# A change to a kernel

A Trainium2 kernel in Tile. Each change is traced through the code before it is run; then its result is given, and at the end why.

## The inputs

From the reference program:

~~~python
D_MODEL = 1024
BATCH = 1
SEQ = 512
DEPTH = 1
GRID_W = 64
CTX_LEN = 256
RMS_EPS = 1e-6
SSD_HEAD_DIM = 64
SSD_WIDTH = D_MODEL
SSD_HEADS = SSD_WIDTH // SSD_HEAD_DIM
SSD_GROUPS = 2
SSD_STATE = 128
SSD_CONV = 3
SSD_CHUNK = 128
SSD_XBC = SSD_WIDTH + 2 * SSD_GROUPS * SSD_STATE
POOL_WINDOWS = (2, 4, 8, 16)
POOL_WIDTH = D_MODEL // 2
POOL_GROUP_DIM = POOL_WIDTH // len(POOL_WINDOWS)
NA_HEAD_DIM = 64
NA_WIDTH = D_MODEL // 2
NA_HEADS = NA_WIDTH // NA_HEAD_DIM
NA_KH = 8
NA_KW = 16
MIX_WIDTH = SSD_WIDTH + POOL_WIDTH + NA_WIDTH
IN_WIDTH = SSD_WIDTH + SSD_XBC + 2 * SSD_HEADS + POOL_WIDTH + 3 * NA_WIDTH
PEER_HEADS = 8
PEER_NKEYS = 128
PEER_EXPERTS = PEER_NKEYS * PEER_NKEYS
PEER_QDIM = 256
PEER_TOPK = 16
PEER_BLOCK = 128
kernel_name = 'hybrid_ssd_pool_natten_peer_dit'
_drawn_inputs = setup_inputs
def setup_inputs(seed: int = 0) -> dict:
    key = jax.random.key(seed)
    ks = jax.random.split(key, 24)
    L, D = DEPTH, D_MODEL
    nrm = lambda k, shape, s: jax.random.normal(k, shape, jnp.float32) * s
    dt0 = jnp.exp(jax.random.uniform(ks[9], (L, 2, SSD_HEADS), jnp.float32, math.log(1e-3), math.log(1e-1)))
    dt_bias = dt0 + jnp.log(-jnp.expm1(-dt0))
    return {
        'x': nrm(ks[0], (BATCH, SEQ, D), 1.0),
        'c': nrm(ks[1], (BATCH, D), 1.0),
        'ctx': nrm(ks[2], (BATCH, CTX_LEN, D), 1.0),
        'c_ctx': nrm(ks[3], (D,), 0.5),
        'ada_w': nrm(ks[4], (L, D, 6 * D), 0.5 * D ** -0.5),
        'ada_b': nrm(ks[5], (L, 6 * D), 0.01),
        'norm1_g': 1.0 + nrm(ks[6], (L, D), 0.01),
        'w_in': nrm(ks[7], (L, D, IN_WIDTH), D ** -0.5),
        'conv_w': nrm(ks[8], (L, SSD_CONV, SSD_XBC), SSD_CONV ** -0.5),
        'conv_b': nrm(ks[10], (L, SSD_XBC), 0.01),
        'a_log': jnp.log(jax.random.uniform(ks[11], (L, 2, SSD_HEADS), jnp.float32, 1.0, 16.0)),
        'dt_bias': dt_bias,
        'd_skip': 1.0 + nrm(ks[12], (L, SSD_HEADS), 0.1),
        'ssd_norm_g': 1.0 + nrm(ks[13], (L, SSD_WIDTH), 0.01),
        'pool_w': nrm(ks[14], (L, len(POOL_WINDOWS), POOL_GROUP_DIM, POOL_GROUP_DIM), POOL_GROUP_DIM ** -0.5),
        'pool_scale': 1.0 + nrm(ks[15], (L, POOL_WIDTH), 0.1),
        'na_rpb': nrm(ks[16], (L, NA_HEADS, 2 * NA_KH - 1, 2 * NA_KW - 1), 0.02),
        'w_out': nrm(ks[17], (L, MIX_WIDTH, D), MIX_WIDTH ** -0.5),
        'norm2_g': 1.0 + nrm(ks[18], (L, D), 0.01),
        'peer_wq': nrm(ks[19], (L, D, PEER_HEADS * PEER_QDIM), D ** -0.5),
        'peer_keys': nrm(ks[20], (L, PEER_HEADS, 2, PEER_NKEYS, PEER_QDIM // 2), (PEER_QDIM // 2) ** -0.5),
        'peer_u': nrm(ks[21], (L, PEER_EXPERTS, D), D ** -0.5),
        'peer_v': nrm(ks[22], (L, PEER_EXPERTS, D), PEER_TOPK ** -0.5),
        'final_g': 1.0 + nrm(ks[23], (D,), 0.01),
    }
def setup_inputs(seed=0):
    import zlib
    import numpy as np
    out = dict(_drawn_inputs(seed))
    spreads = {}
    factors = {'ctx': 3.932,
     'c_ctx': 3.865,
     'ada_b': 5.026,
     'norm1_g': 8.0,
     'conv_b': 64.0,
     'd_skip': 47.216,
     'ssd_norm_g': 64.0,
     'pool_scale': 3.921,
     'na_rpb': 64.0,
     'norm2_g': 64.0,
     'final_g': 34.655}
    for name, (base, spread) in spreads.items():
        noise = np.random.default_rng([zlib.crc32(name.encode()), seed]).standard_normal(out[name].shape)
        drawn = base * np.exp(spread * noise) if base else spread * noise
        out[name] = __import__('jax').numpy.asarray(drawn.astype(out[name].dtype))
    for name, factor in factors.items():
        out[name] = (out[name] * factor).astype(out[name].dtype)
    return out
~~~

## The kernel

This version passes the check below. Parts that the changes do not touch are left out, as marked.

~~~python
import numpy as np
from contextlib import ExitStack
import concourse.bass as bass
import concourse.tile as tile
from concourse import mybir
F32 = mybir.dt.float32
F32R = mybir.dt.float32r
F16 = mybir.dt.float16
I32 = mybir.dt.int32
U32 = mybir.dt.uint32
AF = mybir.ActivationFunctionType
ALU = mybir.AluOpType
AX = mybir.AxisListType
PSUM = bass.MemoryType.PSUM
P = 128
D = 1024
KB = D // P
SEQ = 512
CTX = 256
NTOK = SEQ + CTX
NX = SEQ // P
NT = NTOK // P
NH = 16
HD = 64
XBC0, DT0, PL0, Q0, K0, V0 = 1024, 2560, 2592, 3104, 3616, 4128
EPS = 1e-6
NEG = -3.0e38
MASKED = -1.0e30
TD = 384
TQ = 32
NQ = TD // TQ
GSCALE = 32768.0
WINDOWS = (2, 4, 8, 16)
KCOL = (0, 8, 24, 32)
KVAR = (0, 1, 1, 2)
C_ID, C_U, C_L, C_SU, C_SL, C_ONE, C_SEL = 0, 128, 256, 384, 512, 640, 768
NCST = C_SEL + 4 * 128
# ... lines 38 to 50 left out
def _poolcnt():
    t = np.arange(SEQ)
    out = np.zeros((4, SEQ), np.float32)
    for i, w in enumerate(WINDOWS):
        lo = np.clip(t - w // 2, 0, SEQ - 1)
        hi = np.clip(t + w - w // 2 - 1, 0, SEQ - 1)
        out[i] = 1.0 / (hi - lo + 1)
    return np.ascontiguousarray(np.broadcast_to(out.reshape(1, 4 * SEQ), (P, 4 * SEQ)))
def layout(i):
    f = {k: np.asarray(v) for k, v in i.items()}
    A = {}
# ... lines 62 to 84 left out
    A["rowv"] = np.broadcast_to(rows[None], (P, 80))
    A["rowg"] = np.broadcast_to(np.concatenate([f["norm2_g"][0], f["final_g"]])[None], (P, 2048))
    A["w_in"] = f["w_in"][0]
    wd = np.zeros((D, P), np.float32)
# ... lines 89 to 111 left out
SHAPES = {
    "x": (SEQ, D), "ctx": (CTX, D), "cc": (P, KB * 32), "ada_w": (D, 6 * D), "ada_b": (P, 1536),
    "colv": (P, 76), "rowv": (P, 80), "rowg": (P, 2048), "w_in": (D, 4640), "w_dt": (D, P),
    "w_out": (2048, D), "peer_wq": (D, 2048), "keys": (P, 2048), "pool_w": (P, 512),
    "nabias": (8, 3, P, 256), "peer_ut": (P, P, 8, P), "peer_uv": (P * P, 2 * D),
    "cst": (P, NCST), "pcnt": (P, 4 * SEQ),
}
NAHEAD = 52
AHEAD = [a for a in range(128) if a * NAHEAD % 128 < NAHEAD]
def build(tc, A, out, dbg=None):
    nc = tc.nc
    V, S, G, PE = nc.vector, nc.scalar, nc.gpsimd, nc.tensor
    dbg = dbg or {}
    def dump(name, ap):
        if name in dbg:
            nc.sync.dma_start(dbg[name], ap)
    class Pools:
        def __init__(self):
            self.st = ExitStack()
        def sb(self, name, bufs=1, side="left"):
            with tc.using_default_side(side):
                return self.st.enter_context(tc.tile_pool(name=name, bufs=bufs))
        def ps(self, name, bufs=1, side="left"):
            with tc.using_default_side(side):
                return self.st.enter_context(tc.tile_pool(name=name, bufs=bufs, space=PSUM))
        def close(self):
            self.st.close()
    def split(hi, lo, full, eng=None):
        S.activation(hi, full, AF.Copy)
        (eng or V).tensor_tensor(lo, full, hi.bitcast(F32), ALU.subtract)
    def mm3(ps, ah, al, bh, bl, start, stop):
        PE.matmul(ps, ah, bh, start=start, stop=False)
        PE.matmul(ps, ah, bl, start=False, stop=False)
        PE.matmul(ps, al, bh, start=False, stop=stop)
    def wstream(pools, tag, nraw, nspl, side):
        wr = pools.sb("wraw" + tag, bufs=nraw, side=side)
        ws = pools.sb("wspl" + tag, bufs=nspl, side=side)
        def load(src):
            raw = wr.tile([P, 1024], F32, name="wraw")
            nc.sync.dma_start(raw if len(src.shape) == 2 else raw.rearrange("p (k c) -> p k c", k=src.shape[1]), src)
            return raw
        def spl(raw, nk, eng=None):
            h = ws.tile([P, 1024], F32R, name="wh")
            l = ws.tile([P, 1024], F32R, name="wl")
            split(h, l, raw, eng)
            return h.rearrange("p (k c) -> p k c", k=nk), l.rearrange("p (k c) -> p k c", k=nk)
        return load, spl
    def kpc(src):
        return src.rearrange("(k p) c -> p k c", p=P)
    root = Pools()
    pers = root.sb("pers")
    cc = pers.tile([P, KB, 32], F32, name="cc")
    nc.sync.dma_start(cc, A["cc"].rearrange("p (k c) -> p k c", k=KB))
    cst = pers.tile([P, NCST], F32, name="cst")
    nc.scalar.dma_start(cst, A["cst"])
    ident = cst[:, C_ID:C_ID + P]
    U_in, L_in = cst[:, C_U:C_U + P], cst[:, C_L:C_L + P]
    SU, SL, ONE = cst[:, C_SU:C_SU + P], cst[:, C_SL:C_SL + P], cst[:, C_ONE:C_ONE + P]
    colv = pers.tile([P, 76], F32, name="colv")
    nc.scalar.dma_start(colv, A["colv"])
    rowv = pers.tile([P, 80], F32, name="rowv")
# ... lines 173 to 175 left out
    epsc = pers.tile([P, 1], F32, name="epsc")
    V.memset(epsc, EPS)
    mod = pers.tile([P, 2, 512], F32, name="mod")
    sc1T = pers.tile([P, 2, KB], F32, name="sc1T")
    sh1T = pers.tile([P, 2, KB], F32, name="sh1T")
    sc2T = pers.tile([P, KB], F32, name="sc2T")
    sh2T = pers.tile([P, KB], F32, name="sh2T")
# ... lines 183 to 185 left out
    mix_d = tc.dram_tile([16, P, SEQ], F32, name="mix_d")
    h_d = tc.dram_tile([SEQ, D], F32, name="h_d")
    gd_d = tc.dram_tile([NQ, P, P, TQ], F32, name="gd_d")
    act_d = tc.dram_tile([len(AHEAD), P, TD], F32, name="act_d")
    def rstd_of(pool, ssq, n, width):
        std = pool.tile([P, n], F32, name="std")
        S.activation(std, ssq, AF.Sqrt, bias=epsc, scale=1.0 / width)
        r = pool.tile([P, n], F32, name="rstd")
        V.reciprocal(r, std)
        return r
    nap = Pools()
    na1 = nap.sb("na1")
    kT = na1.tile([P, 4, NTOK], F32, name="kT")
    qT = na1.tile([P, 4, SEQ], F32, name="qT")
    vc = na1.tile([P, 2, 512], F32, name="vc")
    ssdp = Pools()
    si = ssdp.sb("ssdin", side="right")
    xsn = si.tile([P, NT, D], F32, name="xsn")
    Bn = si.tile([P, NT, 256], F32, name="Bn")
    BT = si.tile([P, 2, 770], F32, name="BT")
    CT = si.tile([P, 2, SEQ], F32, name="CT")
    dtn = si.tile([P, 2, NT, NH], F32, name="dtn")
    an = si.tile([P, 2, NT, NH], F32, name="an")
    gp = Pools()
    up = gp.sb("uT", side="right")
    uh = up.tile([P, KB, SEQ], F32R, name="uh")
    ul = up.tile([P, KB, SEQ], F32R, name="ul")
    wload, wspl = wstream(gp, "G", 4, 2, "right")
    psG = gp.ps("psG", bufs=6)
    psT = gp.ps("psT", bufs=2)
    ucp = Pools()
    upc = ucp.sb("uTc")
    uch = upc.tile([P, KB, CTX], F32R, name="uch")
    ucl = upc.tile([P, KB, CTX], F32R, name="ucl")
    ap_ = Pools()
    a1 = ap_.sb("a1")
    def ada_bank(bank, pool):
        adab = pool.tile([P, 512], F32, name="adab")
        nc.scalar.dma_start(adab, A["ada_b"][:, bank * 512:(bank + 1) * 512])
        ps = psG.tile([P, 512], F32, name="acc")
# ... lines 226 to 233 left out
        m = pool.tile([P, 512], F32, name="mod0") if bank == 0 else mod[:, bank - 1, :]
        V.tensor_tensor(m, ps, adab, ALU.add)
        pt = psT.tile([P, 4, P], F32, name="pt")
# ... lines 237 to 239 left out
    def jm(ap):
        return ap.rearrange("p (j m) -> p j m", j=2)
    xin = a1.tile([P, NT, D], F32, name="xin")
    ssq = a1.tile([P, NT], F32, name="ssq")
    for t in range(NT):
        src = A["x"][t * P:(t + 1) * P, :] if t < NX else A["ctx"][(t - NX) * P:(t - NX + 1) * P, :]
        nc.scalar.dma_start(xin[:, t, :], src)
    for t in range(NT):
        junk = a1.tile([P, D], F32, name="junk")
        S.activation(junk, xin[:, t, :], AF.Square, accum_out=ssq[:, t:t + 1])
    rs1 = rstd_of(a1, ssq, NT, D)
    for t in range(NT):
        V.tensor_scalar(xin[:, t, :], xin[:, t, :], rs1[:, t:t + 1], None, ALU.mult)
# ... lines 253 to 256 left out
    for cond, t0, n in ((0, 0, NX), (1, NX, NT - NX)):
        for kb in range(KB):
            pt = psT.tile([P, 4, P], F32, name="pt")
            for j in range(n):
                PE.transpose(pt[:, j, :], xin[:, t0 + j, kb * P:(kb + 1) * P], ident)
            uf = a1.tile([P, 512], F32, name="uf", bufs=2)
# ... lines 263 to 265 left out
            if cond == 0:
                split(uh[:, kb, :], ul[:, kb, :], uf)
            else:
                split(uch[:, kb, :], ucl[:, kb, :], uf[:, :w])
    for nm, ap in (("uh", uh), ("ul", ul), ("uch", uch), ("ucl", ucl)):
        dump(nm, ap.bitcast(F32))
    ap_.close()
    def projT(src, with_ctx=True):
        h, l = wspl(wload(kpc(src)), KB)
        px = psG.tile([P, 512], F32, name="acc")
        pc = psG.tile([P, 512], F32, name="acc") if with_ctx else None
# ... lines 277 to 288 left out
    def projN(c0, nt):
        accs = [psG.tile([P, 512], F32, name="acc") for _ in range(nt)]
        for kk in range(4):
# ... lines 292 to 294 left out
            for t in range(nt):
                for k2 in range(2):
                    k = kk * 2 + k2
                    ah_, al_, tx = (uh, ul, t) if t < NX else (uch, ucl, t - NX)
                    mm3(accs[t], ah_[:, k, tx * P:(tx + 1) * P], al_[:, k, tx * P:(tx + 1) * P],
                        h[:, k2, :], l[:, k2, :], k == 0, k == KB - 1)
        return accs
    cvp = Pools()
    tp = cvp.sb("tmpC", bufs=2, side="right")
    px, pc = projT(A["w_dt"])
    dts = tp.tile([P, NTOK], F32, name="dts", bufs=1)
    S.activation(dts[:, :SEQ], px, AF.Copy)
    S.activation(dts[:, SEQ:], pc[:, :CTX], AF.Copy)
    dtx = tp.tile([P, 2, NT, NH], F32, name="dtx", bufs=1)
    def dir_bc(ap, n):
        return ap.rearrange("p (d h) -> p d h", d=2).unsqueeze(2).broadcast_to([P, 2, n, NH])
    for t0, n in ((0, NX), (NX, NT - NX)):
        pt = psT.tile([P, 4, P], F32, name="pt")
# ... lines 313 to 317 left out
    t1, t2, t3 = (tp.tile([P, 2 * NT * NH], F32, name=nm, bufs=1) for nm in ("sp1", "sp2", "sp3"))
    V.scalar_tensor_tensor(t1, sx, -1.0, sx, ALU.mult, ALU.max)
    S.activation(t1, t1, AF.Exp, scale=-1.0)
# ... lines 321 to 329 left out
    ah = tp.tile([P, 32], F32, name="ah", bufs=1)
# ... lines 331 to 335 left out
    for i in range(2):
        xp = tp.tile([P, 772], F32, name=f"xp{i}", bufs=1)
# ... lines 338 to 340 left out
    for cb in range(12):
# ... lines 342 to 345 left out
        c1 = tp.tile([P, 770], F32, name="c1")
# ... lines 347 to 352 left out
        sT = tp.tile([P, 770], F32, name="sT") if cb < 8 else BT[:, cb - 8, :]
        S.activation(sT, c1, AF.Silu)
        dst = xsn[:, :, cb * P:(cb + 1) * P] if cb < 8 else Bn[:, :, (cb - 8) * P:(cb - 7) * P]
        pt = psT.tile([P, 4, P], F32, name="pt")
        for j in range(4):
            PE.transpose(pt[:, j, :], sT[:, j * P:(j + 1) * P], ident)
        V.tensor_copy(dst[:, 0:4, :], pt)
        pt = psT.tile([P, 4, P], F32, name="pt")
# ... lines 361 to 365 left out
    dump("CT", CT)
    cvp.close()
    for b in range(4):
        px, pc = projT(A["w_in"][:, K0 + b * P:K0 + (b + 1) * P])
        S.activation(kT[:, b, :SEQ], px, AF.Copy)
        S.activation(kT[:, b, SEQ:], pc[:, :CTX], AF.Copy)
    kvp = Pools()
    tv = kvp.sb("tmpV", bufs=2, side="right")
    for t, acc in enumerate(projN(V0, NT)):
        if t < NX:
            vt = tv.tile([P, 512], F32, name="vt")
            V.tensor_copy(vt, acc)
            nc.scalar.dma_start(v_d[t * P:(t + 1) * P, :], vt)
        else:
            V.tensor_copy(vc[:, t - NX, :], acc)
    ucp.close()
    plp = Pools()
    pl1 = plp.sb("pl1")
    pl2 = plp.sb("pl2", bufs=2)
    def ada_rest():
        for r in ada_bank(1, pl1):
            if r is not None:
                V.tensor_copy(jm(sh2T), r[:, 2:4, :, 0])
            yield
        for r in ada_bank(2, pl1):
            if r is not None:
                V.scalar_tensor_tensor(jm(sc2T), r[:, 0:2, :, 0], 1.0, jm(n2g), ALU.add, ALU.mult)
            yield
    ada = ada_rest()
    pend = []
    pw = pl1.tile([P, 4, P], F32, name="pw")
    nc.scalar.dma_start(pw, A["pool_w"].rearrange("p (w t) -> p w t", w=4))
    LP = SEQ + 16
    def pool_out(b, src, dst):
        pp = psG.tile([P, 512], F32, name="acc")
        PE.matmul(pp, pw[:, b, :], src[:, 8:520], start=True, stop=True)
        S.activation(dst[:, 8:520], pp, AF.Copy, scale=pscale[:, b:b + 1])
        nc.scalar.dma_start(mix_d[8 + b], dst[:, 8:520])
    for b in range(4):
        pcnt = pl2.tile([P, SEQ], F32, name="pcnt")
# ... lines 406 to 408 left out
        pl = pl2.tile([P, LP], F32, name="pl")
# ... lines 410 to 412 left out
        a, bb = pl2.tile([P, LP], F32, name="pa"), pl2.tile([P, LP], F32, name="pb")
# ... lines 414 to 422 left out
        if len(pend) > 1:
            pool_out(*pend.pop(0))
    for b in range(4):
        px, _ = projT(A["w_in"][:, Q0 + b * P:Q0 + (b + 1) * P], False)
        next(ada, None)
        if pend and b:
            pool_out(*pend.pop(0))
        V.tensor_scalar(qT[:, b, :].rearrange("p (g r c) -> p r g c", g=4, c=16),
                        px.rearrange("p (r g c) -> p r g c", g=4, c=16), HD ** -0.5, None, ALU.mult)
    for half in range(2):
        for t, acc in enumerate(projN(half * 512, NX)):
            zt = tv.tile([P, 512], F32, name="zt")
# ... lines 435 to 438 left out
    dump("mod", mod)
    plp.close()
    kvp.close()
    gp.close()
    natp = Pools()
    nat = natp.sb("na2", bufs=2)
    mixN = natp.sb("na3").tile([P, 4, SEQ], F32, name="mixN")
    mp = Pools()
    m1 = mp.sb("m1", side="right")
    m2 = mp.sb("m2", bufs=2, side="right")
    psM = mp.ps("psM", bufs=3)
    psT = mp.ps("psT2", bufs=2)
    psY = mp.ps("psY", bufs=1)
    HC = NT * NH
    af = an[:, 0].rearrange("p t h -> p (t h)")
    ab = an[:, 1].rearrange("p t h -> p (t h)")
    def decay(mask, mov, nm):
        ps = psM.tile([P, 512], F32, name="mm")
        PE.matmul(ps[:, :HC], mask, mov, start=True, stop=True)
        d = m1.tile([P, NT, NH], F32, name=nm)
        S.activation(d.rearrange("p t h -> p (t h)"), ps[:, :HC], AF.Exp)
        return d
# ... lines 461 to 465 left out
    def hbc(ap):
        return ap.unsqueeze(2).broadcast_to([P, ap.shape[1], HD])
    def hv(ap):
        return ap.rearrange("p (h q) -> p h q", q=HD)
    def step(prev, c, w, to, nxt):
        xd = m2.tile([P, D], F32, name="xd")
# ... lines 472 to 474 left out
        for g in range(2):
            gs = slice(g * 512, (g + 1) * 512)
            ps = psM.tile([P, 512], F32, name="mm")
            PE.matmul(ps, Bn[:, c, g * P:(g + 1) * P], xd[:, gs], start=True, stop=True)
            if prev is None:
                S.activation(nxt[:, gs], ps, AF.Copy)
            else:
                V.tensor_tensor(nxt[:, gs], nxt[:, gs], ps, ALU.add)
    SB = m1.tile([P, 4, D], F32, name="SB")
    state = {}
    def ssd_ctx():
        sa = m2.tile([P, D], F32, name="sfw")
        step(None, 5, enB, toB, sa)
        step(sa, 4, enB, toB, SB[:, 3, :])
        sf = m2.tile([P, D], F32, name="sfw")
        step(None, 4, enF, toF, sf)
        state["f"] = m2.tile([P, D], F32, name="sfw")
        step(sf, 5, enF, toF, state["f"])
        for c in (3, 2, 1):
            step(SB[:, c, :], c, enB, toB, SB[:, c - 1, :])
    def hb(ap):
        return ap.unsqueeze(2).broadcast_to([P, 4, P])
    def mb(ap):
        return ap.unsqueeze(1).broadcast_to([P, 4, P])
    def ssd_chunk(c):
        sf = state["f"]
        ct = slice(c * P, (c + 1) * P)
        cbU, cbL = [], []
        for g in range(2):
            ps = psM.tile([P, 512], F32, name="mm")
            PE.matmul(ps[:, :P], BT[:, g, ct], CT[:, g, ct], start=True, stop=True)
            u_ = m2.tile([P, P], F32, name=f"cbU{g}")
            l_ = m2.tile([P, P], F32, name=f"cbL{g}")
# ... lines 508 to 511 left out
        y = m2.tile([P, D], F32, name="y")
        G.tensor_tensor(hv(y), hv(xsn[:, c, :]), hbc(rowv[:, 64:80]), ALU.mult)
        zt = m2.tile([P, D], F32, name="ztl", bufs=1)
        nc.sync.dma_start(zt, zs_d[ct, :])
        for g in range(2):
            gs = slice(g * 512, (g + 1) * 512)
            yd = psY.tile([P, 512], F32, name=f"yd{g}")
            for hq in range(2):
                h0 = g * 8 + hq * 4
                hs = slice(h0, h0 + 4)
                mf = m2.tile([P, 4, P], F32, name="mf")
                G.tensor_tensor(mf, mb(U_in), hb(an[:, 0, c, hs]), ALU.mult)
                mbk = m2.tile([P, 4, P], F32, name="mbk")
                G.tensor_tensor(mbk, mb(L_in), hb(an[:, 1, c, hs]), ALU.mult)
                ps = psM.tile([P, 512], F32, name="mm")
                PE.matmul(ps, SU, mf.rearrange("p a b -> p (a b)"), start=True, stop=False)
                PE.matmul(ps, SL, mbk.rearrange("p a b -> p (a b)"), start=False, stop=True)
                ee = m2.tile([P, 4, P], F32, name="ee")
                S.activation(ee.rearrange("p a b -> p (a b)"), ps, AF.Exp)
                t1 = m2.tile([P, 4, P], F32, name="t1")
                t2 = m2.tile([P, 4, P], F32, name="t2")
                G.tensor_tensor(t1, mb(cbU[g]), hb(dtn[:, 0, c, hs]), ALU.mult)
                G.tensor_tensor(t2, mb(cbL[g]), hb(dtn[:, 1, c, hs]), ALU.mult)
                V.tensor_tensor(t1, t1, t2, ALU.add)
                V.tensor_tensor(t1, t1, ee, ALU.mult)
# ... lines 537 to 540 left out
            for st, dec in ((sf, inF), (SB[:, c, :], inB)):
                ps = psM.tile([P, 512], F32, name="mm")
                PE.matmul(ps, CT[:, g, ct], st[:, gs], start=True, stop=True)
                tmp = m2.tile([P, 512], F32, name="ytmp")
# ... lines 545 to 547 left out
        if c < 3:
            state["f"] = m2.tile([P, D], F32, name="sfw")
            step(sf, c, enF, toF, state["f"])
        if "yraw" in dbg:
            nc.sync.dma_start(dbg["yraw"][ct, :], y)
        V.tensor_tensor(y, y, zt, ALU.mult)
        sq = m2.tile([P, 1], F32, name="ysq")
        S.activation(zt, y, AF.Square, accum_out=sq)
        rs = rstd_of(m2, sq, 1, D)
        V.tensor_scalar(y, y, rs, None, ALU.mult)
        for q4 in range(2):
            b4 = slice(q4 * 4, q4 * 4 + 4)
            pt = psT.tile([P, 4, P], F32, name="pt")
            for j in range(4):
                b = q4 * 4 + j
                PE.transpose(pt[:, j, :], y[:, b * P:(b + 1) * P], ident)
            ft = m2.tile([P, 4, P], F32, name="ft")
            V.tensor_tensor(ft, pt, sng[:, b4].unsqueeze(2).broadcast_to([P, 4, P]), ALU.mult)
            nc.scalar.dma_start(mix_d[b4, :, ct].rearrange("b p t -> p b t"), ft)
    def attention(g):
        vl = nat.tile([P, 2, 512], F32, name="vl")
        vsrc = v_d.rearrange("(r c) d -> r c d", c=64)
        for hf in range(2):
            for r in range(4):
                nc.sync.dma_start(vl[r * 32:(r + 1) * 32, hf, :], vsrc[hf * 4 + r, KCOL[g]:KCOL[g] + 32, :])
        for hp in range(4):
            po = psY.tile([P, P], F32, name="po")
            for hh in range(2):
                h = hp * 2 + hh
                hr = slice(64 * hh, 64 * hh + 64)
                nb = nat.tile([P, 256], F32, name="nb", bufs=3)
                nc.sync.dma_start(nb, A["nabias"][h, KVAR[g]])
                sps = psM.tile([P, 512], F32, name="mm")
                lq = qT[hr, hp, g * P:(g + 1) * P]
# ... lines 582 to 585 left out
                pr = nat.tile([P, 512], F32, name="pr", bufs=3)
                mx = nat.tile([P, 4], F32, name="mx", bufs=3)
# ... lines 588 to 590 left out
                sm = nat.tile([P, 4], F32, name="sm", bufs=3)
                S.activation(pr[:, 0:256], pr[:, 0:256], AF.Exp, bias=mx[:, 2:3], accum_out=sm[:, 0:1])
                S.activation(pr[:, 256:512], sps[:, 256:512], AF.Exp, bias=mx[:, 2:3], accum_out=sm[:, 1:2])
                V.tensor_tensor(sm[:, 2:3], sm[:, 0:1], sm[:, 1:2], ALU.add)
                V.reciprocal(sm[:, 3:4], sm[:, 2:3])
                V.tensor_scalar(pr, pr, sm[:, 3:4], None, ALU.mult)
                pt = psT.tile([P, 4, P], F32, name="pt")
                for j in range(4):
                    PE.transpose(pt[:, j, :], pr[:, j * P:(j + 1) * P], ident)
                pT = nat.tile([P, 4, P], F32, name="pT", bufs=3)
                S.activation(pT, pt, AF.Copy)
                for j in range(4):
                    vv = vl[:, j, h * 64:(h + 1) * 64] if j < 2 else vc[:, j - 2, h * 64:(h + 1) * 64]
                    PE.matmul(po[64 * hh:64 * hh + 64, :], vv, pT[:, j, :], start=j == 0, stop=j == 3)
            S.activation(mixN[:, hp, :].rearrange("p (r c) -> p r c", c=64)[:, :, g * 16:(g + 1) * 16],
# ... lines 606 to 611 left out
    for b in range(4):
        nc.scalar.dma_start(mix_d[12 + b], mixN[:, b, :])
    natp.close()
    nap.close()
    wop = Pools()
    wload, wspl = wstream(wop, "O", 4, 3, "left")
    mxp = Pools()
    mxb = mxp.sb("mixB")
    mBh = mxb.tile([P, 8, SEQ], F32R, name="mBh")
    mBl = mxb.tile([P, 8, SEQ], F32R, name="mBl")
# ... lines 622 to 625 left out
    ssd_chunk(3)
    mp.close()
    ssdp.close()
    dump("mBh", mBh.bitcast(F32))
    dump("mBl", mBl.bitcast(F32))
    rp = Pools()
    r1 = rp.sb("r1", side="right")
    u2h = r1.tile([P, KB, SEQ], F32R, name="u2h")
    u2l = r1.tile([P, KB, SEQ], F32R, name="u2l")
    u2G = r1.tile([P, D], F32, name="u2G")
    idxG = r1.tile([P, P], I32, name="idxG")
    gG = r1.tile([P, P], F32, name="gG")
    psUp = rp.ps("psU", bufs=2)
    op = Pools()
    o1 = op.sb("o1", side="right")
    psO = op.ps("psO", bufs=4)
    psT = op.ps("psT3", bufs=2)
    mAh = o1.tile([P, 8, SEQ], F32R, name="mAh")
    mAl = o1.tile([P, 8, SEQ], F32R, name="mAl")
    for t in range(NX):
        ts_ = slice(t * P, (t + 1) * P)
        raw = wload(mix_d[0:8, :, ts_].rearrange("k p t -> p k t"))
        split(mAh[:, :, ts_], mAl[:, :, ts_], raw.rearrange("p (k t) -> p k t", k=8))
    dump("mAh", mAh.bitcast(F32))
    dump("mAl", mAl.bitcast(F32))
    h = o1.tile([P, NX, D], F32, name="h")
    for t in range(NX):
        nc.scalar.dma_start(h[:, t, :], A["x"][t * P:(t + 1) * P, :])
    def row_bc(dst, ps_of, bank, j0):
        for j in range(2):
            ps = ps_of()
            PE.matmul(ps, cst[:, C_SEL + (j0 + j) * P:C_SEL + (j0 + j + 1) * P], mod[:, bank - 1, :],
                      start=True, stop=True)
            S.activation(dst[:, j * 512:(j + 1) * 512], ps, AF.Copy)
    def psu():
        return psUp.tile([P, 512], F32, name="pu")
    g1r = o1.tile([P, D], F32, name="g1r")
    row_bc(g1r, psu, 1, 0)
    for half in range(2):
        hs = slice(half * 512, (half + 1) * 512)
        accs = [psO.tile([P, 512], F32, name="acc") for _ in range(NX)]
        for oi, kk in enumerate((4, 5, 6, 7, 0, 1, 2, 3)):
            hh_, ll_ = wspl(wload(kpc(A["w_out"][kk * 256:(kk + 1) * 256, hs])), 2)
            for t in range(NX):
                for k2 in range(2):
                    k = kk * 2 + k2
                    mh, ml, kx = (mAh, mAl, k) if k < 8 else (mBh, mBl, k - 8)
                    mm3(accs[t], mh[:, kx, t * P:(t + 1) * P], ml[:, kx, t * P:(t + 1) * P],
                        hh_[:, k2, :], ll_[:, k2, :], oi == 0 and k2 == 0, oi == 7 and k2 == 1)
        for t in range(NX):
            tmp = o1.tile([P, 512], F32, name="otmp", bufs=2)
            V.tensor_tensor(tmp, accs[t], g1r[:, hs], ALU.mult)
            G.tensor_tensor(h[:, t, hs], h[:, t, hs], tmp, ALU.add)
    mxp.close()
    wop.close()
    wop = Pools()
    wload, wspl = wstream(wop, "E", 7, 4, "left")
    dump("h", h)
    for t in range(NX):
        nc.scalar.dma_start(h_d[t * P:(t + 1) * P, :], h[:, t, :])
    def u_block(uhh, ull):
        pu = psu()
        for k in range(KB):
            mm3(pu[:, :TD], uhh[:, k, :], ull[:, k, :], u2h[:, k, 0:TD], u2l[:, k, 0:TD], k == 0, k == KB - 1)
        return pu
    def ahead_steps(depth):
        n = len(AHEAD)
        raw, spl = {}, {}
        for i in range(n):
            for m in range(i, n if depth() else i + 1):
                if m not in raw and m <= i + 2 * depth():
                    raw[m] = wload(A["peer_ut"][AHEAD[m]])
                if m not in spl and m <= i + depth():
                    spl[m] = wspl(raw[m], KB, G)
            pu = u_block(*spl.pop(i))
            act = u1.tile([P, TD], F32, name="act0")
            S.activation(act, pu[:, :TD], AF.Gelu)
            nc.scalar.dma_start(act_d[i], act)
            yield
    u_depth = [0]
    ahead = ahead_steps(lambda: u_depth[0])
    o2p = Pools()
    o2 = o2p.sb("o2", side="right")
    ssq = o2.tile([P, NX], F32, name="ssq2")
    junk = o2.tile([P, D], F32, name="junk2")
    for t in range(NX):
        S.activation(junk, h[:, t, :], AF.Square, accum_out=ssq[:, t:t + 1])
    rs2 = rstd_of(o2, ssq, NX, D)
    for t in range(NX):
        V.tensor_scalar(h[:, t, :], h[:, t, :], rs2[:, t:t + 1], None, ALU.mult)
    for kb in range(KB):
        pt = psT.tile([P, 4, P], F32, name="pt")
        for t in range(NX):
            PE.transpose(pt[:, t, :], h[:, t, kb * P:(kb + 1) * P], ident)
        uf = o2.tile([P, 512], F32, name="uf2", bufs=2)
        V.tensor_scalar(uf, pt.rearrange("p a b -> p (a b)"), sc2T[:, kb:kb + 1], sh2T[:, kb:kb + 1], ALU.mult, ALU.add)
        split(u2h[:, kb, :], u2l[:, kb, :], uf)
    n2row = o2.tile([P, D], F32, name="n2row")
    nc.scalar.dma_start(n2row, A["rowg"][:, 0:D])
    bcr = o2.tile([P, D], F32, name="bcr")
    row_bc(bcr, psu, 2, 0)
    G.tensor_tensor(bcr, bcr, n2row, ALU.mult)
    G.tensor_tensor(bcr, bcr, n2row, ALU.add)
    G.tensor_tensor(u2G, h[:, 3, :], bcr, ALU.mult)
    bcr2 = o2.tile([P, D], F32, name="bcr2")
    row_bc(bcr2, psu, 1, 2)
    G.tensor_tensor(u2G, u2G, bcr2, ALU.add)
    dump("u2h", u2h.bitcast(F32))
    dump("u2G", u2G)
    o2p.close()
    op.close()
    tkp = Pools()
    tk = tkp.sb("tk1", side="right")
    tkps = Pools()
    psT = tkps.ps("psT4", bufs=1)
    u1p = Pools()
    u1 = u1p.sb("u1", bufs=3, side="right")
    scp = Pools()
    sc1 = scp.sb("sc1", side="right")
    sc2 = scp.sb("sc2", bufs=2, side="right")
    iota16 = tk.tile([P, 16, P], F16, name="iota16")
    G.iota(iota16, pattern=[[1, 16], [0, P]], base=0, channel_multiplier=0, allow_small_or_imprecise_dtypes=True)
    iotaA = tk.tile([P, P, 8], F16, name="iotaA")
    G.iota(iotaA, pattern=[[1, P], [0, 8]], base=0, channel_multiplier=0, allow_small_or_imprecise_dtypes=True)
    cds = [sc1.tile([P, 136], F32, name=f"cand{i}") for i in range(2)]
    for cd in cds:
        G.memset(cd, NEG)
    vv_ = [sc1.tile([P, 8, 2, 16], F32, name=f"v{t}") for t in range(NX)]
    ix_ = [tk.tile([P, 8, 2, 16], U32, name=f"ix{t}") for t in range(NX)]
    i1T = tk.tile([P, TD], F16, name="i1T")
    i2T = tk.tile([P, TD], F16, name="i2T")
    ghT = tk.tile([P, TD], F16, name="ghT")
    glT = tk.tile([P, TD], F16, name="glT")
    def top16(v, ix, s, n):
        s2 = sc2.tile([P, n], F32, name=f"s{n}")
        V.max(v[:, 0:8], s)
        V.max_index(ix[:, 0:8], v[:, 0:8], s)
        V.match_replace(s2, v[:, 0:8], s, NEG)
        V.max(v[:, 8:16], s2)
        V.max_index(ix[:, 8:16], v[:, 8:16], s2)
    ts_a = [tk.tile([P, 8, 16], F32, name=f"ts{t}") for t in range(NX)]
    pos_a = [tk.tile([P, 8, 16], U32, name=f"pos{t}") for t in range(NX)]
    def scores(hi, pq):
        keys = sc1.tile([P, P], F32, name="keys", bufs=2)
        nc.scalar.dma_start(keys, A["keys"][:, hi * P:(hi + 1) * P])
        qk = sc1.tile([P, 512], F32, name="qk", bufs=2)
        S.activation(qk, pq, AF.Copy)
        ps = psO.tile([P, 512], F32, name="acc")
        for t in range(NX):
            PE.matmul(ps[:, t * P:(t + 1) * P], qk[:, t * P:(t + 1) * P], keys, start=True, stop=True)
        sc = sc1.tile([P, NX, P], F32, name="sc", bufs=3)
        S.activation(sc, ps.rearrange("p (t k) -> p t k", t=NX), AF.Copy)
        if "sc" in dbg:
            nc.sync.dma_start(dbg["sc"][:, :, hi, :], sc)
        hh, i = hi // 2, hi % 2
        for t in range(NX):
# ... lines 782 to 803 left out
    for hi in range(16):
        hh_, ll_ = wspl(wload(kpc(A["peer_wq"][:, hi * P:(hi + 1) * P])), KB, G)
        pq = psO.tile([P, 512], F32, name="acc")
        for k in range(KB):
            mm3(pq, hh_[:, k, :], ll_[:, k, :], u2h[:, k, :], u2l[:, k, :], k == 0, k == KB - 1)
        if pend is not None:
            scores(*pend)
# ... lines 811 to 814 left out
    scores(*pend)
    scp.close()
    order.close()
    order = ExitStack()
    order.enter_context(tc.manual_schedule())
    u_depth[0] = 2
    gdp = Pools()
    tk2 = gdp.sb("tk2", bufs=2, side="right")
    slots = {}
    def route(t):
        ix, ts, pos = ix_[t], ts_a[t], pos_a[t]
        g = tk2.tile([P, 16, 8], F32, name="g")
        e = tk2.tile([P, 8, 16], F32, name="e")
        V.tensor_tensor(e, ts, ts[:, :, 0:1].broadcast_to([P, 8, 16]), ALU.subtract)
        S.activation(e, e, AF.Exp)
        es = tk2.tile([P, 8], F32, name="es")
# ... lines 831 to 834 left out
        pf = tk2.tile([P, 16, 8], F32, name="pf")
        V.tensor_copy(pf, pi)
        a4i = tk2.tile([P, 16, 8], I32, name="a4i")
        V.tensor_scalar(a4i, pi, 4, None, ALU.logical_shift_right)
        a15i = tk2.tile([P, 16, 8], I32, name="a15i")
        V.tensor_scalar(a15i, pi, 15, None, ALU.bitwise_and)
        j1 = tk2.tile([P, 16, 8], F16, name="j1")
        V.scalar_tensor_tensor(j1, pf, -120.0, a4i, ALU.add, ALU.max)
        j2 = tk2.tile([P, 16, 8], F16, name="j2")
# ... lines 844 to 846 left out
        for i, jj in ((0, j1), (1, j2)):
            it = tk2.tile([P, 16, 8], F16, name="it")
            V.tensor_copy(it, ix[:, :, i, :].bitcast(I32).rearrange("p h j -> p j h"))
            eq = tk2.tile([P, 16, P], F16, name="eq", bufs=1)
            V.tensor_tensor(eq, iota16, jj.rearrange("p k h -> p (k h)").unsqueeze(1).broadcast_to([P, 16, P]), ALU.is_equal)
            eqv = eq.rearrange("p j (k h) -> p j k h", h=8)
            V.tensor_tensor(eqv, eqv, it.unsqueeze(2).broadcast_to([P, 16, 16, 8]), ALU.mult)
            for w in (8, 4, 2):
                V.tensor_tensor(eq[:, 0:w, :], eq[:, 0:w, :], eq[:, w:2 * w, :], ALU.add)
            r = tk2.tile([P, P], F32, name=f"ri{i}")
            V.tensor_tensor(r, eq[:, 0, :], eq[:, 1, :], ALU.add)
            res.append(r)
            if i == 0:
                yield
        g = g.rearrange("p k h -> p (k h)")
        if "idx" in dbg:
            for nm, ap in (("i1", res[0]), ("i2", res[1]), ("g", g)):
                nc.sync.dma_start(dbg["idx"][nm][t * P:(t + 1) * P, :], ap)
        slots[t] = (res[0], res[1], g)
        yield
    gs2 = gdp.sb("gd2", bufs=2, side="right")
    psD = gdp.ps("psD", bufs=4)
    def slots_T(t):
        pt = psT.tile([P, 4, P], F32, name="pt")
        for j, s in enumerate(slots[t]):
            PE.transpose(pt[:, j, :], s, ident)
        ts_ = slice(t * P, (t + 1) * P)
        S.activation(i1T[:, ts_], pt[:, 0, :], AF.Copy)
        S.activation(i2T[:, ts_], pt[:, 1, :], AF.Copy)
        S.activation(ghT[:, ts_], pt[:, 2, :], AF.Copy, scale=GSCALE)
        V.scalar_tensor_tensor(glT[:, ts_], pt[:, 2, :], GSCALE, ghT[:, ts_], ALU.mult, ALU.subtract)
    def weights_T(t, nxt):
        for q8 in range(16):
            if q8 % 4 == 0:
                stg = gs2.tile([P, P, TQ], F32, name="stg")
            ts_ = slice(t * P + q8 * 8, t * P + q8 * 8 + 8)
            def tb(ap):
                return ap[:, ts_].unsqueeze(1).broadcast_to([P, P, 8])
            ob = gs2.tile([P, P, 8], F16, name="ob", bufs=3)
            V.tensor_tensor(ob, iotaA, tb(i2T), ALU.is_equal)
            oa = gs2.tile([P, P, 8], F16, name="oa", bufs=1)
            V.tensor_tensor(oa, iotaA, tb(i1T), ALU.is_equal)
            oh = gs2.tile([P, P, 8], F16, name="oh", bufs=3)
            V.tensor_tensor(oh, oa, tb(ghT), ALU.mult)
            ol = gs2.tile([P, P, 8], F16, name="ol", bufs=3)
            V.tensor_tensor(ol, oa, tb(glT), ALU.mult)
            for q4 in range(2):
                ps = psD.tile([P, 4, P], F32, name="gdps")
                for j in range(4):
                    tt = q4 * 4 + j
                    PE.matmul(ps[:, j, :], ob[:, :, tt], oh[:, :, tt], start=True, stop=False)
                    PE.matmul(ps[:, j, :], ob[:, :, tt], ol[:, :, tt], start=False, stop=True)
                t0 = q8 % 4 * 8 + q4 * 4
                S.activation(stg[:, :, t0:t0 + 4].rearrange("p a t -> p t a"), ps, AF.Copy, scale=1.0 / GSCALE)
            if q8 % 4 == 2:
                next(nxt, None)
            if q8 in (1, 2, 4, 6, 7, 9, 10, 12, 14):
                next(ahead, None)
            if q8 == 13 and t < 2:
                slots_T(t + 1)
            if q8 % 4 == 3:
                nc.scalar.dma_start(gd_d[t * 4 + q8 // 4], stg)
    def go_ahead(n):
        for _ in range(n):
            next(ahead, None)
    go_ahead(4)
    for _ in route(0):
        pass
    go_ahead(4)
    slots_T(0)
    for t in range(3):
        nxt = route(t + 1)
        weights_T(t, nxt)
        for _ in nxt:
            pass
        if t == 2:
            V.tensor_copy(gG, slots[3][2])
            V.scalar_tensor_tensor(idxG, slots[3][0], 128.0, slots[3][1], ALU.mult, ALU.add)
    for _ in ahead:
        pass
    order.close()
    gdp.close()
    tkps.close()
    u1p.close()
    tkp.close()
    ep = Pools()
    e1 = ep.sb("e1", side="right")
    esp = Pools()
    ex = esp.sb("ex", bufs=2)
    gl = esp.sb("gl", bufs=6)
    gt = esp.sb("gt", bufs=5, side="right")
    psV = ep.ps("psV", bufs=1)
    accT = [[psV.tile([P, 512], F32, name=f"pv{t}{hf}") for hf in range(2)] for t in range(3)]
    accG = e1.tile([P, D], F32, name="accG")
    G.memset(accG, 0.0)
    actG = e1.tile([P, P], F32, name="actG")
    wG = e1.tile([P, P], F32, name="wG")
    rows, ld, sp, ac, ww, gq, gw = {}, {}, {}, {}, {}, {}, {}
    def e_gather(k):
        rows[k] = gt.tile([P, 2 * D], F32, name="row")
        G.indirect_dma_start(out=rows[k], out_offset=None, in_=A["peer_uv"],
                             in_offset=bass.IndirectOffsetOnAxis(ap=idxG[:, k:k + 1], axis=0))
    def e_dot(k):
        row = rows[k]
        V.tensor_tensor_reduce(row[:, 0:D], row[:, 0:D], u2G, 1.0, 0.0, ALU.mult, ALU.add, actG[:, k:k + 1])
        S.activation(actG[:, k:k + 1], actG[:, k:k + 1], AF.Gelu)
        V.tensor_tensor(wG[:, k:k + 1], actG[:, k:k + 1], gG[:, k:k + 1], ALU.mult)
    def e_acc(k):
        row = rows.pop(k)
        S.activation(row[:, D:2 * D], row[:, D:2 * D], AF.Copy, scale=wG[:, k:k + 1])
        G.tensor_tensor(accG, accG, row[:, D:2 * D], ALU.add)
    def e_load(a):
        if a in AHEAD:
            x = gl.tile([P, TD], F32, name="acl")
            nc.sync.dma_start(x, act_d[AHEAD.index(a)])
        else:
            x = wload(A["peer_ut"][a])
        ld[a] = (x, wload(A["peer_uv"][a * P:(a + 1) * P, D:2 * D]))
    def e_weights(a):
        if a % 4 == 0:
            gq[0] = gl.tile([P, NQ, 4 * TQ], F32, name="gd", bufs=3)
            nc.sync.dma_start(gq[0], gd_d[:, :, a:a + 4, :].rearrange("q b a t -> b q (a t)"))
        gd = gq[0][:, :, a % 4 * TQ:(a % 4 + 1) * TQ]
        gw[a] = gd
    def e_split_u(a):
        if a not in AHEAD:
            sp[a, 0] = wspl(ld[a][0], KB)
    def e_split_v(a):
        sp[a, 1] = wspl(ld[a][1], 2)
    def e_u(a):
        if a in AHEAD:
            ac[a] = ld[a][0]
            return
        pu = u_block(*sp.pop((a, 0)))
        ac[a] = ex.tile([P, TD], F32, name="act")
        S.activation(ac[a], pu[:, :TD], AF.Gelu)
    def e_w(a):
        x = ac.pop(a)
        xq = x.rearrange("p (q t) -> p q t", q=NQ)
        V.tensor_tensor(xq, xq, gw.pop(a), ALU.mult)
        wh = ex.tile([P, TD], F32R, name="wwh")
        wl = ex.tile([P, TD], F32R, name="wwl")
        split(wh, wl, x)
        ww[a] = (wh, wl)
    def e_v(a):
        wh, wl = ww.pop(a)
        vh, vl = sp.pop((a, 1))
        for t in range(3):
            for hf in range(2):
                mm3(accT[t][hf], wh[:, t * P:(t + 1) * P], wl[:, t * P:(t + 1) * P], vh[:, hf, :], vl[:, hf, :],
                    a == 0, a == P - 1)
    def within(f, i):
        if 0 <= i < P:
            f(i)
    with tc.manual_schedule():
        for i in range(-4, P + 1):
            within(e_load, i + 4)
            within(e_gather, i + 4)
            within(e_weights, i + 2)
            within(e_dot, i)
            within(e_split_u, i + 2)
            within(e_split_v, i + 1)
            within(e_u, i + 1)
            within(e_w, i + 1)
            within(e_acc, i)
            within(e_v, i)
    esp.close()
    wop.close()
    fp = Pools()
    f1 = fp.sb("f1")
    g2r = f1.tile([P, D], F32, name="g2r")
    row_bc(g2r, psu, 2, 2)
    fgr = f1.tile([P, D], F32, name="fgr")
    nc.scalar.dma_start(fgr, A["rowg"][:, D:2 * D])
    hx = f1.tile([P, NX, D], F32, name="hx")
    for t in range(NX):
        nc.sync.dma_start(hx[:, t, :], h_d[t * P:(t + 1) * P, :])
    fsq = f1.tile([P, NX], F32, name="fsq")
    for t in range(NX):
        ft = f1.tile([P, D], F32, name="ft", bufs=2)
        for hf in range(2):
            hs = slice(hf * 512, (hf + 1) * 512)
            src = accT[t][hf] if t < 3 else accG[:, hs]
            if "peer" in dbg:
                V.tensor_copy(ft[:, hs], src)
                nc.sync.dma_start(dbg["peer"][t * P:(t + 1) * P, hs], ft[:, hs])
            V.tensor_tensor(ft[:, hs], src, g2r[:, hs], ALU.mult)
        V.tensor_tensor(ft, ft, hx[:, t, :], ALU.add)
        sqj = f1.tile([P, D], F32, name="sqj")
        S.activation(sqj, ft, AF.Square, accum_out=fsq[:, t:t + 1])
        r = rstd_of(f1, fsq[:, t:t + 1], 1, D)
        V.scalar_tensor_tensor(ft, ft, r, fgr, ALU.mult, ALU.mult)
        nc.sync.dma_start(out[t * P:(t + 1) * P, :], ft)
    fp.close()
    ep.close()
    rp.close()
    root.close()
def kernel(**inputs):
    import concourse.bacc as _bacc
    from concourse.bass_utils import run_bass_kernel_spmd as _run
    arrays = layout(inputs)
    nc = _bacc.Bacc("TRN2", target_bir_lowering=False, num_devices=1)
    A = {n: nc.dram_tensor("in_" + n, SHAPES[n], F32, kind="ExternalInput").ap() for n in SHAPES}
    out = nc.dram_tensor("out_0", (SEQ, D), F32, kind="ExternalOutput").ap()
    with tile.TileContext(nc) as tc:
        build(tc, A, out)
    r = _run(nc, [{"in_" + n: arrays[n] for n in SHAPES}], core_ids=[0])
    return r.results[0]["out_0"].reshape(1, SEQ, D)
~~~

## The check

Each version is built for the chip and then run in the instruction-level simulator with its race detector on. The run must end, and the outputs must be finite and agree with the reference within bounds. A version can fail by a data race, a semaphore race, a deadlock, NaN or inf, wrong values, a read of memory that it has not written, or a refusal by the build. The simulator fills memory that was never written with NaN and refuses most reads of bytes that still belong to an earlier tile. Tile gives a tile its slot at its first write; tiles of one tag take their slots in the order in which the code first writes them, while other ready work may be reordered; a deadlock over slots is found when the kernel is built.

## Change 1, to the kernel above

~~~diff
--- before.py
+++ after.py
@@ -934,9 +934,13 @@
     esp = Pools()
     ex = esp.sb("ex", bufs=2)
     gl = esp.sb("gl", bufs=6)
-    gt = esp.sb("gt", bufs=5, side="right")
+    gt = esp.sb("gt", bufs=4, side="right")
     psV = ep.ps("psV", bufs=1)
     accT = [[psV.tile([P, 512], F32, name=f"pv{t}{hf}") for hf in range(2)] for t in range(3)]
+    g2r = e1.tile([P, D], F32, name="g2r")
+    fgr = e1.tile([P, D], F32, name="fgr")
+    hx = e1.tile([P, NX, D], F32, name="hx")
+    fsq = e1.tile([P, 2 * NX], F32, name="fsq")
     accG = e1.tile([P, D], F32, name="accG")
     G.memset(accG, 0.0)
     actG = e1.tile([P, P], F32, name="actG")
@@ -964,7 +968,7 @@
         ld[a] = (x, wload(A["peer_uv"][a * P:(a + 1) * P, D:2 * D]))
     def e_weights(a):
         if a % 4 == 0:
-            gq[0] = gl.tile([P, NQ, 4 * TQ], F32, name="gd", bufs=3)
+            gq[0] = gl.tile([P, NQ, 4 * TQ], F32, name="gd", bufs=2)
             nc.sync.dma_start(gq[0], gd_d[:, :, a:a + 4, :].rearrange("q b a t -> b q (a t)"))
         gd = gq[0][:, :, a % 4 * TQ:(a % 4 + 1) * TQ]
         gw[a] = gd
@@ -984,20 +988,43 @@
         x = ac.pop(a)
         xq = x.rearrange("p (q t) -> p q t", q=NQ)
         V.tensor_tensor(xq, xq, gw.pop(a), ALU.mult)
-        wh = ex.tile([P, TD], F32R, name="wwh")
-        wl = ex.tile([P, TD], F32R, name="wwl")
+        wh = ex.tile([P, TD], F32R, name="wwh", bufs=3)
+        wl = ex.tile([P, TD], F32R, name="wwl", bufs=3)
         split(wh, wl, x)
         ww[a] = (wh, wl)
-    def e_v(a):
-        wh, wl = ww.pop(a)
-        vh, vl = sp.pop((a, 1))
-        for t in range(3):
-            for hf in range(2):
-                mm3(accT[t][hf], wh[:, t * P:(t + 1) * P], wl[:, t * P:(t + 1) * P], vh[:, hf, :], vl[:, hf, :],
-                    a == 0, a == P - 1)
+    def e_v(a, t):
+        wh, wl = ww[a]
+        vh, vl = sp[a, 1]
+        for hf in range(2):
+            mm3(accT[t][hf], wh[:, t * P:(t + 1) * P], wl[:, t * P:(t + 1) * P], vh[:, hf, :], vl[:, hf, :],
+                a == 0, a == P - 1)
+    def f_load():
+        nc.sync.dma_start(fgr, A["rowg"][:, D:2 * D])
+        for t in (3, 0, 1, 2):
+            nc.sync.dma_start(hx[:, t, :], h_d[t * P:(t + 1) * P, :])
+        row_bc(g2r, psu, 2, 2)
+    def final(t):
+        ft = hx[:, t, :]
+        sqj = fx.tile([P, D], F32, name="sqj")
+        for hf in range(2):
+            hs = slice(hf * 512, (hf + 1) * 512)
+            src = accT[t][hf] if t < 3 else accG[:, hs]
+            if "peer" in dbg:
+                V.tensor_copy(sqj[:, hs], src)
+                nc.sync.dma_start(dbg["peer"][t * P:(t + 1) * P, hs], sqj[:, hs])
+            V.tensor_tensor(sqj[:, hs], src, g2r[:, hs], ALU.mult)
+            V.tensor_tensor(ft[:, hs], sqj[:, hs], ft[:, hs], ALU.add)
+            S.activation(sqj[:, hs], ft[:, hs], AF.Square, accum_out=fsq[:, 2 * t + hf:2 * t + hf + 1])
+        V.tensor_tensor(fsq[:, 2 * t:2 * t + 1], fsq[:, 2 * t:2 * t + 1], fsq[:, 2 * t + 1:2 * t + 2], ALU.add)
+        r = rstd_of(fx, fsq[:, 2 * t:2 * t + 1], 1, D)
+        for hf in range(2):
+            hs = slice(hf * 512, (hf + 1) * 512)
+            V.scalar_tensor_tensor(ft[:, hs], ft[:, hs], r, fgr[:, hs], ALU.mult, ALU.mult)
+            nc.sync.dma_start(out[t * P:(t + 1) * P, hs], ft[:, hs])
     def within(f, i):
         if 0 <= i < P:
             f(i)
+    LAST = 3
     with tc.manual_schedule():
         for i in range(-4, P + 1):
             within(e_load, i + 4)
@@ -1009,36 +1036,21 @@
             within(e_u, i + 1)
             within(e_w, i + 1)
             within(e_acc, i)
-            within(e_v, i)
+            if 0 <= i < P - LAST:
+                for t in range(3):
+                    e_v(i, t)
+                del ww[i], sp[i, 1]
+            if i == 100:
+                f_load()
+        fx = esp.sb("fx", bufs=1)
+        final(3)
+        for t in range(3):
+            for a in range(P - LAST, P):
+                e_v(a, t)
+            final(t)
     esp.close()
+    ep.close()
     wop.close()
-    fp = Pools()
-    f1 = fp.sb("f1")
-    g2r = f1.tile([P, D], F32, name="g2r")
-    row_bc(g2r, psu, 2, 2)
-    fgr = f1.tile([P, D], F32, name="fgr")
-    nc.scalar.dma_start(fgr, A["rowg"][:, D:2 * D])
-    hx = f1.tile([P, NX, D], F32, name="hx")
-    for t in range(NX):
-        nc.sync.dma_start(hx[:, t, :], h_d[t * P:(t + 1) * P, :])
-    fsq = f1.tile([P, NX], F32, name="fsq")
-    for t in range(NX):
-        ft = f1.tile([P, D], F32, name="ft", bufs=2)
-        for hf in range(2):
-            hs = slice(hf * 512, (hf + 1) * 512)
-            src = accT[t][hf] if t < 3 else accG[:, hs]
-            if "peer" in dbg:
-                V.tensor_copy(ft[:, hs], src)
-                nc.sync.dma_start(dbg["peer"][t * P:(t + 1) * P, hs], ft[:, hs])
-            V.tensor_tensor(ft[:, hs], src, g2r[:, hs], ALU.mult)
-        V.tensor_tensor(ft, ft, hx[:, t, :], ALU.add)
-        sqj = f1.tile([P, D], F32, name="sqj")
-        S.activation(sqj, ft, AF.Square, accum_out=fsq[:, t:t + 1])
-        r = rstd_of(f1, fsq[:, t:t + 1], 1, D)
-        V.scalar_tensor_tensor(ft, ft, r, fgr, ALU.mult, ALU.mult)
-        nc.sync.dma_start(out[t * P:(t + 1) * P, :], ft)
-    fp.close()
-    ep.close()
     rp.close()
     root.close()
 def kernel(**inputs):
~~~

### Trace

1. Hunks in order.
   - Pools: `gt` goes from `bufs=5` to `bufs=4` (tag `row`, 8192 bytes a slot). `g2r`, `fgr`, `hx` and `fsq` move into `e1`.
   - `e_weights`: tag `gd` goes from 3 to 2 slots.
   - `e_w`: `wwh` and `wwl` go from 2 to 3 slots.
   - `e_v` takes `t` and no longer pops. `f_load` and `final` are new, and `LAST = 3`.
   - Loop: `e_v` is called per `t` for `i < 125`, `f_load()` runs at `i == 100`, and the tail computes trips 125..127 per `t`, each followed by `final(t)`. `fx` is a new left-side pool.
   - Closing: the old `fp` block is removed, and `ep.close()` now precedes `wop.close()`.

2. Does tag `gd` fit in 2 slots? The tile for a=0 is first written at i=-2, and a=4 at i=2. The last reader of tile 0 is `e_w(3)` at i=2, so tiles 0 and 4 are both live there. Tile 8 is written at i=6, after tile 0's readers at i≤2. The last, a=124, is written at i=122, when only 120 is still live. Two slots are enough.

3. Do `wwh`/`wwl` and the splits hold through the tail? `e_w(125)` comes at i=124, when `ww[124]` is still waiting for `e_v(124)`. At i=125 `e_w(126)` makes 125 and 126 live, and at i=126 `e_w(127)` makes three. Three slots match.
   For tag `wh` of `wspl` (4 slots), the worst case with no AHEAD index is i=125: u127, v126, v125 and u126 are live, which is four. At i=126 `split_v(127)` gives v125, v126, v127 and u127, since u126 was used by `e_u(126)` at i=125. This also fits exactly.

4. Does `row` fit in 4 slots? The unchanged order inside one trip is `within(e_gather, i + 4)`, then `e_weights`, `within(e_dot, i)`, the splits, `e_u`, `e_w`, then `within(e_acc, i)`.
   - i=-4 writes row 0, i=-3 row 1, i=-2 row 2, i=-1 row 3. No `e_dot` or `e_acc` has run, because both are guarded by `0 <= i`. All four slots are taken.
   - i=0: `e_gather(4)` is `G.indirect_dma_start(out=rows[k], ...)`, the first write of a fifth `row` tile, so it must get row 0's slot.
   - Row 0's accessors are the gather, `e_dot(0)`, the `S.activation(row[:, D:2 * D], ...)` of `e_acc(0)`, and last `G.tensor_tensor(accG, accG, row[:, D:2 * D], ALU.add)`. That add is written later in the same trip i=0.

5. Can that add go before the gather? Both are issued on `G`, and the loop is under `with tc.manual_schedule():`, so the written order is the order laid down. The gather for row 4 stands ahead of the add for row 0 on the Pool queue. The Trainium skill's PSUM page describes the GpSimd queue as strict FIFO, and its DMA page says that a DMA's semaphore wait happens on the issuing sequencer before dispatch. The gather therefore holds Pool until row 0 is released, and row 0 is released only by an instruction behind the gather.
   Row 0 cannot be freed by another engine, because the final reader is on `G` itself. Row 1 is freed no earlier, at i=1. The cycle is: gather 4 waits for the slot of row 0, that slot waits for the add of row 0, and the add waits for its turn behind gather 4.

6. Is the count right against the old constant? In trip i the live rows at the gather are i, i+1, i+2, i+3 and the new i+4, which makes five. The old `bufs=5` is exactly that number, so the former code had no spare slot. At a middle trip, i=60, gather 64 needs row 60's slot while `e_acc(60)` is still to come, so the shortage is in every trip. It is met first at i=0.

7. Does the space still fit? Known bytes per partition are these.
   - Left: raw 28672, splits 32768, `act` 3072, `wwh`/`wwl` 9216, `acl` 9216, `gd` 12288, `fx` about 4160, giving 99392.
   - Printed `pers`: about 11088.
   - Right: `r1` 37888, `e1` about 29728, `gt` 32768.
   - Sum: 210864, against about 208 KiB. That leaves about 2 KB, but a few lines of `pers` are left out, so the total is not exact. The printed lines show a fit.

8. Does `f_load` disturb PSUM? `row_bc(g2r, psu, 2, 2)` takes tag `pu`, two slots, each read by an `S.activation` right after its matmul. The earlier `pu` of `e_u(101)` was already drained by its Gelu, in order. `mod` and `cst` are in `pers` and live. `h_d` was stored before, and the loads of `hx` are tracked through that tile of DRAM. All of `g2r`, `fgr` and `hx` are written at i=100, before `final(3)`.

9. Is `final` legal? `accT[t][hf]` is one PSUM input beside `g2r` in SBUF, and `accG` is in SBUF. `sqj` halves are written before `S.activation` overwrites them. Both halves' `accum_out` columns are written before the add into column `2 * t`. While `final(0)` reads its two banks, the PE writes `accT[1]`, which is in other banks: six `pv` banks and two `pu` banks make eight. Accumulation still starts only at `a == 0` and stops at `a == P - 1`. No fault is visible here.

10. Are pools closed in stack order? On the left `fx`, `gl` and `ex` go before `wop`; on the right `gt` goes before `e1`, then `r1`. The order is consistent.

11. Weighing: the remaining places hold on the printed lines. The shortage in `row` is reached in trip i=0 under the written order, and every schedule that keeps Pool's order meets it. The only doubt is whether the manual schedule really keeps the written order on `G`; if it let the add pass ahead of the gather, the loop would run. The forecast is a slot deadlock that the build finds at the fifth `row` tile.

Verdict before the run: it deadlocks (chance of passing: 7 in 100).

### Result

The version deadlocked.

~~~text
DeadlockException: Deadlock detected!
Tile row_9809 (needed by I-9812, InstDMACopy from kernel.py::951) is waiting for a slot of tag 'row' (without tag= or offset=, a tile's tag is its name) of pool 'gt' (bufs=4); all of that tag's slots are held by row_9762, row_9770, row_9778, row_9788.
Tile wraw_10102 (needed by I-10103, InstDMACopy from kernel.py::151) is waiting for a slot of tag 'wraw' (without tag= or offset=, a tile's tag is its name) of pool 'wrawE' (bufs=7); all of that tag's slots are held by wraw_10058, wraw_10100, wraw_9878, wraw_9943, wraw_9945, wraw_9989, wraw_9991.
If the tiles on a line above must be live at the same time, raise bufs= for their tag or give some of them another tag.
  line 1063, in kernel: with tile.TileContext(nc) as tc:
~~~

## Trying a fix

Steps 4 and 5 found this: `row_9809` is row 4, and `row_9762`, `row_9770`, `row_9778`, `row_9788` are rows 0 to 3. The `wrawE` line follows, as later splits wait behind `e_dot(4)`. Space (step 7) excludes a fifth slot, so each gather must follow the freeing add.

~~~diff
--- before.py
+++ after.py
@@ -1029,5 +1029,5 @@
         for i in range(-4, P + 1):
             within(e_load, i + 4)
-            within(e_gather, i + 4)
+            within(e_gather, i + 3)
             within(e_weights, i + 2)
             within(e_dot, i)
~~~

Trip i now gathers row i+3, so rows i to i+3 are live: four, the size of `gt`. Row 4 is gathered in trip 1, behind the add of trip 0 on Pool, and the cycle is gone. Rows 0 to 127 are all still gathered before their `e_dot`. No space is added. The remaining risk is the thin SBUF margin, with some lines left out, or a fault in the new tail that the deadlock hid. Chance of passing: 88 in 100.

The patched version passed the check.

The run confirms that the patch closes the slot cycle and that the space fits, left-out lines included; the patched version was not run on a chip. The patch cures the fault for the check and keeps all of change 1; the gather's written lead over `e_dot`, which change 1 had left at four trips, is now three. Another place, untried, is `within(e_gather, i + 4)` placed after `within(e_acc, i)`, which gives Pool the same order of adds and gathers.

## Why change 1 failed

The deciding rule is that, where `tc.manual_schedule()` keeps an engine's written order, a tile's first write may not wait for a slot that only a later instruction in that order can free. The slot rule comes from the check and the message, the order from the code under `tc.manual_schedule()`. Before the change `bufs=5` protected these lines: the fifth row had a slot of its own, so the gather could stand ahead of the add.

On a chip. The build stops while the instructions are being ordered, so no program exists and nothing reaches a chip.

The trace in hindsight. Steps 4 to 6 decided it, and their count of live rows is right. Step 6 goes too far where it says that "the shortage is in every trip": the first four gathers, in trips -4 to -1, find free slots, and no row is gathered after trip 123, so the count falls short only in trips 0 to 123. Step 8 is false where it says "The earlier `pu` of `e_u(101)` was already drained by its Gelu": 101 * 52 % 128 is 4, below 52, so 101 is in `AHEAD` and `e_u(101)` makes no `pu`; the latest is from `e_u(100)` at i=99. The bank finding stands. Step 7 rested on left-out lines of `pers`; the patched version keeps these pools and passes, so the fit is settled. Step 11's doubt, whether the written order on `G` is kept, is settled by the message. No step foresaw the `wraw` wait; the patched version leaves `bufs=7` there as it was and passes, which agrees with the try's reading that this wait only follows from the first.

To carry over. When a change cuts `bufs` on a tag in a manually scheduled software pipeline, count the live tiles at the first write of the new one, including every tile whose releasing use is written later on the same engine, in the same trip or a later one.
